# A change to a kernel

A Trainium2 kernel in raw Bass. Each change is traced through the code before it is run; then its result is given, and at the end why.

## The inputs

From the reference program:

~~~python
D_MODEL = 1024
BATCH = 1
SEQ = 256
DEPTH = 1
DEC_BATCH = 1
DEC_SEQ = 1024
PAST_LEN = 128
SSD_D_INNER = 1024
SSD_HEAD_DIM = 64
SSD_N_HEADS = SSD_D_INNER // SSD_HEAD_DIM
SSD_N_GROUPS = 2
SSD_D_STATE = 64
SSD_CONV = 5
SSD_CHUNK = 128
SSD_CONV_DIM = SSD_D_INNER + 2 * SSD_N_GROUPS * SSD_D_STATE
ATTN_HEADS = 8
ATTN_HEAD_DIM = 64
ATTN_V_DIM = 2 * ATTN_HEAD_DIM
ATTN_QK_WIDTH = ATTN_HEADS * 2 * ATTN_HEAD_DIM
ATTN_V_WIDTH = ATTN_HEADS * ATTN_V_DIM
Q_BLOCK = 128
REL_BUCKETS = 32
REL_MAX_DIST = 128
PEER_N_KEYS = 128
PEER_N_EXPERTS = PEER_N_KEYS * PEER_N_KEYS
PEER_HEADS = 8
PEER_D_KEY = 128
PEER_TOPK = 16
PEER_TOKEN_BLOCK = 128
IN_WIDTH = SSD_D_INNER + SSD_CONV_DIM + 2 * SSD_N_HEADS + 2 * ATTN_QK_WIDTH + ATTN_V_WIDTH + 2 * D_MODEL
EPS = 1e-6
kernel_name = "hybrid_ssd_diffattn_peer_encoder"
~~~

The reference program's inputs, by name, type and shape:

~~~text
x_prompt: float32 [1, 256, 1024]
x_sample: float32 [1, 1024, 1024]
rel_bias: float32 [32, 8]
norm1_gain: float32 [1, 1024]
w_in: float32 [1, 1024, 7456]
conv_w: float32 [1, 5, 1, 1280]
conv_b: float32 [1, 1280]
dt_bias_f: float32 [1, 16]
dt_bias_b: float32 [1, 16]
a_log_f: float32 [1, 16]
a_log_b: float32 [1, 16]
d_skip: float32 [1, 16]
ssd_norm_gain: float32 [1, 1024]
w_ssd_proj: float32 [1, 1024, 1024]
q_norm_gain: float32 [1, 64]
k_norm_gain: float32 [1, 64]
lambda_q1: float32 [1, 64]
lambda_k1: float32 [1, 64]
lambda_q2: float32 [1, 64]
lambda_k2: float32 [1, 64]
subln_gain: float32 [1, 128]
w_attn_proj: float32 [1, 1024, 1024]
w_out: float32 [1, 1024, 1024]
norm2_gain: float32 [1, 1024]
peer_w_q: float32 [1, 1024, 1024]
peer_sub_keys: float32 [1, 2, 128, 64]
peer_u: float32 [1, 16384, 1024]
peer_v: float32 [1, 16384, 1024]
~~~

## The kernel

This version passes the check below. Parts that the changes do not touch are left out, as marked.

~~~python
import math
from contextlib import ExitStack
import concourse.bass as bass
from concourse import mybir
F32 = mybir.dt.float32
U32 = mybir.dt.uint32
ALU = mybir.AluOpType
ACT = mybir.ActivationFunctionType
AX = mybir.AxisListType
P = 128
D = 1024
DC = D // P
PROMPT, SAMPLE = 256, 1024
T = PROMPT + SAMPLE
# ... lines 15 to 19 left out
HEADS, HD = 8, 64
CONV = 5
CONV_TILES = 10
ROW_Z, ROW_XBC, ROW_Q, ROW_K, ROW_GS, ROW_GA = 0, 1024, 2304, 3328, 4352, 5376
PROJ_TILES = 50
KEYS, TOPK, PHEADS = 128, 16, 8
REL, REL_MAX = 32, 128
GB = 3
GT = GB * P
TD = T - GT
DB = TD // P
LAM_INIT = 0.8 - 0.6 * math.exp(-0.3 * 0)
class Chain:
    def __init__(self, eng, sem, base=0):
        self.eng, self.sem, self.n = eng, sem, base
    def step(self, ins):
        ins.then_inc(self.sem, 1)
        self.n += 1
    def settle(self):
        self.eng.wait_ge(self.sem, self.n)
# ... lines 40 to 42 left out
class Consts:
# ... lines 44 to 48 left out
    def software_semaphore(self, name):
# ... lines 50 to 54 left out
def constants(nc, ctx):
# ... lines 56 to 60 left out
    shaped = ctx.enter_context(nc.semaphore("c_shaped"))
    with nc.Block() as block:
        @block.gpsimd
        def _(pool):
            pool.memset(c.ones[:], 1.0).then_inc(filled, 1)
            pool.wait_ge(filled, 1)
            pool.affine_select(out=c.ident[:], in_=c.ones[:], compare_op=ALU.is_equal, fill=0.0, base=0,
                               pattern=[[-1, P]], channel_multiplier=1).then_inc(shaped, 1)
            pool.affine_select(out=c.exchange[:], in_=c.ones[:], compare_op=ALU.is_equal, fill=0.0, base=1 - P,
                               pattern=[[1, P]], channel_multiplier=1).then_inc(shaped, 1)
            pool.wait_ge(shaped, 2)
    return c
def project(nc, c, x, gain1, w_feat, w_v, w_dt, feat, v_tok, dt_tok):
    with ExitStack() as ctx:
        sb = lambda n, s, d=F32: ctx.enter_context(nc.sbuf_tensor(n, s, d))
        sem = c.semaphore
        FR = mybir.dt.float32r
        PASSES = ((0, 0), (0, 1), (1, 0))
        x_in = [sb(f"x_in{b}", [P, D]) for b in range(2)]
# ... lines 80 to 91 left out
        turned = [ctx.enter_context(nc.psum_tensor(f"turned{b}", [P, 4, P], F32)) for b in range(2)]
# ... lines 93 to 97 left out
        xt_done, x_hi, x_lo = sem("p_xt_done"), sem("p_x_hi"), sem("p_x_lo")
# ... lines 99 to 103 left out
        stored = [c.software_semaphore(f"p_stored{b}") for b in range(2)]
# ... lines 105 to 110 left out
        with nc.Block() as block:
            @block.sync
            def _(sp):
# ... lines 114 to 121 left out
                def load_v(k):
                    b = v_piece_of(k) % 2
                    sp.wait_ge(w_lo, v_piece_of(k) - 1)
                    sp.dma_start(raw[b][:], w_v[:, k, :]).then_inc(raw_in[b], 16)
# ... lines 126 to 270 left out
            def _(pool):
                def part_lo(piece, b, hi, lo):
                    pool.wait_ge(w_hi, piece + 1)
                    nc.gpsimd.tensor_tensor(lo, raw[b][:], hi.bitcast(F32), ALU.subtract).then_inc(w_lo, 1)
                def x_part_lo(n):
                    for q in range(2):
                        at = (slice(None), slice(4 * q, 4 * q + 4), slice(n * P, (n + 1) * P))
# ... lines 278 to 313 left out
def ssd(nc, c, feat, dt_tok, conv_w, conv_b, vec32, d_col, gain, yn_feat):
    QUADS, C4 = 4, 4 * SSD_HD
    EB = 4
    PADW = 2 * (CONV - 1) + T
    CONVW = PADW - (CONV - 1)
# ... lines 319 to 325 left out
    with ExitStack() as ctx:
        sb = lambda n, s, d=F32: ctx.enter_context(nc.sbuf_tensor(n, s, d))
        ps = lambda n, s: ctx.enter_context(nc.psum_tensor(n, s, F32))
        sem = c.semaphore
        upto, since = sb("upto", [P, P]), sb("since", [P, P])
        after, before = sb("after", [P, P]), sb("before", [P, P])
# ... lines 332 to 362 left out
        py = [ps(f"py{b}", [P, 512]) for b in range(2)]
# ... lines 364 to 369 left out
        x_in, z_in = sem("s_x_in"), sem("s_z_in")
# ... lines 371 to 384 left out
        with nc.Block() as block:
# ... lines 386 to 528 left out
            def _(pe):
# ... lines 530 to 541 left out
                for k in range(2 * TB):
                    g, ch = k // TB, k % TB
                    rows = slice(64 * g, 64 * g + 64)
# ... lines 545 to 604 left out
            def _(dve):
# ... lines 606 to 609 left out
                def conv(j, tile, chain, done):
                    for k in range(CONV):
                        src, wk = xpad[j][:, k:k + CONVW], cw[:, tile, k:k + 1]
# ... lines 613 to 621 left out
                def tap(q, j, k):
                    src, wk = xpad[j][:, k:k + CONVW], cw[:, bass.ds(2 * q + j, 1), k:k + 1].rearrange("p a b -> p (a b)")
# ... lines 624 to 671 left out
                base = dq.n
# ... lines 673 to 759 left out
def attention(nc, c, feat, v_tok, rel_bias, bucket_hot, q_gain, k_gain, lam_vecs, sub_gain, o_feat):
# ... lines 761 to 780 left out
    EB = 5
# ... lines 782 to 784 left out
    with ExitStack() as ctx:
        sb = lambda n, s, d=F32: ctx.enter_context(nc.sbuf_tensor(n, s, d))
        ps = lambda n, s: ctx.enter_context(nc.psum_tensor(n, s, F32))
        sem = c.semaphore
# ... lines 789 to 795 left out
        FR = mybir.dt.float32r
# ... lines 797 to 842 left out
        with nc.Block() as block:
            @block.sync
            def _(sp):
# ... lines 846 to 856 left out
                for h in range(HEADS):
# ... lines 858 to 863 left out
                    def load_v(j):
                        t0, n = SEQS[j]
                        sp.dma_start(vh[j][:], v_tok[t0:t0 + n, h * P:(h + 1) * P].rearrange("(c p) n -> p c n", p=P)).then_inc(v_in[j], 16)
# ... lines 867 to 883 left out
            def _(pool):
# ... lines 885 to 893 left out
                pool.affine_select(out=pick.rearrange("r j (a b) -> r j a b", a=2), in_=pick.rearrange("r j (a b) -> r j a b", a=2),
                                   compare_op=ALU.not_equal, fill=1.0, base=0, pattern=[[-2, 16], [-1, 2], [0, 64]],
                                   channel_multiplier=1)
                pool.affine_select(out=pick_o[:], in_=pick_o[:], compare_op=ALU.not_equal, fill=1.0, base=0,
                                   pattern=[[-1, HEADS], [0, P]], channel_multiplier=1).then_inc(pool_c, 1)
# ... lines 899 to 992 left out
            def _(pe):
# ... lines 994 to 1019 left out
                def scores(n, h):
                    q0, k0, keys = blocks[n][:3]
                    kn = min(512, keys)
                    for s in range(0, keys, 512):
                        for m in range(2):
                            rows = slice(64 * m, 64 * m + 64)
# ... lines 1026 to 1101 left out
            def _(dve):
# ... lines 1103 to 1133 left out
                def add_bias(n, h, odd):
                    b, keys, at = n % EB, blocks[n][2], blocks[n][3]
# ... lines 1136 to 1197 left out
def mix(nc, c, x, feat, yn_feat, o_feat, w_ssd, w_attn, w_out, gain2, h_tok, hn_tok, mixed):
    FR = mybir.dt.float32r
    PASSES = ((0, 0), (0, 1), (1, 0))
    NT = 2 * DC
    with ExitStack() as ctx:
        sb = lambda n, s, d=F32: ctx.enter_context(nc.sbuf_tensor(n, s, d))
        sem = c.semaphore
        src = [sb(f"mx_src{j}", [P, DC, T], FR) for j in range(2)]
        piece = [sb(f"mx_piece{b}", [P, T]) for b in range(2)]
# ... lines 1207 to 1216 left out
        turned = [ctx.enter_context(nc.psum_tensor(f"mx_turned{b}", [P, 4, P], F32)) for b in range(2)]
# ... lines 1218 to 1223 left out
        src_hi, src_lo, w_hi, w_lo, src_used = (sem(f"m_{n}") for n in ("src_hi", "src_lo", "w_hi", "w_lo", "src_used"))
        tile_done, sig_done, gated = sem("m_tile_done"), sem("m_sig_done"), sem("m_gated")
        x_in = [c.software_semaphore(f"m_x_in{b}") for b in range(2)]
# ... lines 1227 to 1231 left out
        with nc.Block() as block:
            @block.sync
            def _(sp):
                def load_piece(k):
                    if k >= 2:
                        sp.wait_ge(src_lo, k - 1)
                    rows = (yn_feat, o_feat)[k // DC][k % DC * P:(k % DC + 1) * P, :]
                    sp.dma_start(piece[k % 2][:], rows).then_inc(piece_in[k % 2], 16)
# ... lines 1240 to 1243 left out
                def load_gate(n):
# ... lines 1245 to 1248 left out
                    row = (ROW_GS, ROW_GA)[n // DC] + n % DC * P
                    sp.dma_start(gate[n % 2][:], feat[row:row + P, :]).then_inc(gate_in[n % 2], 16)
# ... lines 1251 to 1261 left out
                for n in range(2, NT):
# ... lines 1263 to 1266 left out
                    if n == DC:
                        for k in range(DC + 2, NT):
# ... lines 1269 to 1275 left out
                with sp.Fori(2, TB // 2) as i:
                    for b in range(2):
                        sp.wait_ge(h_done, 2 * i + b + 1)
                        sp.dma_start(h_tok[bass.ds((2 * i + b) * P, P), :], xb[b]).then_inc(h_stored[b], 16)
                for b in range(2):
                    sp.wait_ge(h_stored[b], 16 * (TB // 2))
# ... lines 1282 to 1303 stand in the diff
                with pool.Fori(1, TB // 2) as i:
                    for b in range(2):
                        pool.wait_ge(h_stored[b], 16 * i)
                        pool.wait_ge(hn_done, 2 * i + b - 1)
                        pool.dma_start(xb[b], x[bass.ds((2 * i + b) * P, P), :]).then_inc(x_in[b], 16)
            @block.scalar
            def _(act):
                def piece_hi(k):
# ... lines 1312 to 1314 left out
                    nc.scalar.activation(src[0][:, k % DC, :], piece[k % 2][:], ACT.Copy).then_inc(src_hi, 1)
                def part_hi(n):
# ... lines 1317 to 1319 left out
                    nc.scalar.activation(whole(w[n % 2][0]), raw[n % 2][:], ACT.Copy).then_inc(w_hi, 1)
# ... lines 1321 to 1341 left out
            def _(pe):
                def tile(n, b, by_piece=None, last_use=False):
# ... lines 1344 to 1346 left out
                    for k in range(DC):
                        if by_piece is not None:
                            pe.wait_ge(src_lo, by_piece + k + 1)
# ... lines 1350 to 1367 left out
                def turn(n):
                    b = n % 2
                    pe.wait_ge(hn_done, n + 1)
                    for q in range(2):
                        pe.wait_ge(xn2_done, 2 * n)
                        for j in range(4):
                            last = nc.tensor.transpose(turned[q][:, j, :], hn[b][:, (4 * q + j) * P:(4 * q + j + 1) * P], c.ident[:])
# ... lines 1375 to 1384 left out
                    if n:
                        turn(n - 1)
# ... lines 1387 to 1393 stand in the diff
                    if n < DC:
                        nc.vector.tensor_tensor(mixed[:, n, :], accf[n % 2][:, 0:T], g, ALU.mult).then_inc(gated, 1)
                    else:
                        nc.vector.tensor_tensor(g, accf[n % 2][:, 0:T], g, ALU.mult).then_inc(gated, 1)
                        dve.wait_ge(gated, n + 1)
                        nc.vector.tensor_tensor(mixed[:, n - DC, :], mixed[:, n - DC, :], g, ALU.add).then_inc(mixed_done, 1)
                dve.wait_ge(g2_in, 16)
                def normalise(i, b):
                    n = 2 * i + b
                    dve.wait_ge(h_sum, n + 1)
                    dve.wait_ge(x_in[b], 16 * (i + 1))
                    nc.vector.tensor_tensor(xb[b], accf[b][:, 0:D], xb[b], ALU.add).then_inc(h_done, 1)
                    dve.wait_ge(sq_done, n + 1)
                    nc.vector.tensor_scalar(rt[:, b:b + 1], ms[:, b:b + 1], 1.0 / D, EPS, ALU.mult, ALU.add).then_inc(ms_done, 1)
# ... lines 1408 to 1412 left out
                    for q in range(2):
                        dve.wait_ge(hn_turned, 2 * n + q + 1)
                        nc.vector.tensor_tensor(mixed[:, 4 * q:4 * q + 4, bass.ds(n * P, P)], turned[q][:],
                                                g2[:, 4 * q:4 * q + 4].unsqueeze(2).broadcast_to([P, 4, P]),
# ... lines 1417 to 1421 left out
                dve.wait_ge(hn_stored[0], 32)
                with dve.Fori(2, TB // 2) as i:
# ... lines 1424 to 1433 stand in the diff
        sem = c.semaphore
        wq = sb("r_wq", [P, DC, D])
        key = sb("r_key", [P, KEYS])
        qb = sb("r_q", [P, PHEADS, P])
        cut = sb("r_cut", [P, 16, KEYS])
        top = sb("r_top", [P, 16, TOPK])
        topi = sb("r_topi", [P, 16, TOPK], U32)
        topf = sb("r_topf", [P, 16, TOPK])
        cand = sb("r_cand", [P, PHEADS, CANDS])
# ... lines 1443 to 1451 stand in the diff
        gsum = sb("r_gsum", [P, PHEADS])
        pace = sb("r_pace", [P, 32])
        out = sb("r_out", [P, 3, T])
        pq = ps("r_pq", [P, PHEADS, P])
# ... lines 1456 to 1458 left out
        w_in = [sem(f"r_w_in{j}") for j in range(PHEADS // 2)]
        rank_done, q_done, q_copied, sc_done, sc_read = (sem(f"r_{n}") for n in ("rank", "q_done", "q_copied", "sc_done", "sc_read"))
        dve_q, dve_f, pos_done, gate_done = (sem(f"r_{n}") for n in ("dve_q", "dve_f", "pos_done", "gate_done"))
        marked, folded, pick_done = ([sem(f"r_{n}{j}") for j in range(2)] for n in ("marked", "folded", "pick_done"))
        shift_done, exp_done, turned, kept, stored = (sem(f"r_{n}") for n in ("shift_done", "exp_done", "turned", "kept", "stored"))
        with nc.Block() as block:
            @block.sync
            def _(sp):
                for h in range(PHEADS):
                    sp.dma_start(wq[:, :, h * P:(h + 1) * P], w_q[:, :, h * P:(h + 1) * P]).then_inc(w_in[h // 2], 16)
                sp.dma_start(key[:], keys).then_inc(key_in, 16)
                for k in range(DC):
                    sp.dma_start(xn2_feat[k * P:(k + 1) * P, :], xn[:, k, :]).then_inc(stored, 16)
                sp.wait_ge(kept, TB)
                sp.dma_start(routed, out[:]).then_inc(stored, 16)
# ... lines 1474 to 1484 stand in the diff
                                                ALU.mult).then_inc(folded[j], 1)
                        for fold in range(4):
                            width = TOPK >> (fold + 1)
                            pool.wait_ge(folded[j], 4 * n + fold + 1)
                            if width > 1:
                                nc.gpsimd.tensor_tensor(hit[j][:, :, 0:width], hit[j][:, :, 0:width], hit[j][:, :, width:2 * width],
                                                        ALU.add).then_inc(folded[j], 1)
                            else:
                                pool.wait_ge(turned, n)
                                nc.gpsimd.tensor_tensor(pick[j][:].unsqueeze(2), hit[j][:, :, 0:1], hit[j][:, :, 1:2],
                                                        ALU.add).then_inc(pick_done[j], 1)
            @block.scalar
            def _(act):
                def keep_queries(n):
                    act.wait_ge(q_done, n + 1)
                    act.wait_ge(sc_done, n)
                    nc.scalar.activation(qb[:], pq[:], ACT.Copy).then_inc(q_copied, 1)
                def gates_and_keys(n):
                    act.wait_ge(shift_done, n + 1)
                    nc.scalar.activation(gate[:], gate[:], ACT.Exp).then_inc(exp_done, 1)
                    act.wait_ge(turned, n + 1)
                    nc.scalar.activation(out[:, :, bass.ds(n * P, P)], pt[:], ACT.Copy).then_inc(kept, 1)
# ... lines 1507 to 1512 left out
            def _(pe):
# ... lines 1514 to 1530 left out
                def turn(n):
# ... lines 1532 to 1536 left out
                    last.then_inc(turned, 1)
# ... lines 1538 to 1549 left out
            def _(dve):
                dve.wait_ge(rank_done, 1)
                PER = 12
                def finish(n):
                    dve.wait_ge(exp_done, n + 1)
                    nc.vector.tensor_reduce(gsum[:], gate[:], AX.X, ALU.add).then_inc(dve_f, 1)
# ... lines 1556 to 1563 left out
                def block_of(n, more):
# ... lines 1565 to 1568 left out
                    def step(ins):
                        ins.then_inc(dve_q, 1)
                        links[0] += 1
                    def settle():
                        dve.wait_ge(dve_q, n * PER + links[0])
                        beat()
                    def top16(rows, val, idx, src, cut_, after_max, after_first):
# ... lines 1576 to 1580 left out
                        for j in range(rows):
                            nc.vector.max_index(idx[:, j, 0:8], val[:, j, 0:8], src[:, j, :])
                            ins = nc.vector.match_replace(cut_[:, j, :], val[:, j, 0:8], src[:, j, :], -3e38)
                        step(ins)
                        settle()
                        after_first()
                        for j in range(rows):
                            ins = nc.vector.max(val[:, j, 8:16], cut_[:, j, :])
                        step(ins)
                        settle()
                        for j in range(rows):
                            ins = nc.vector.max_index(idx[:, j, 8:16], val[:, j, 8:16], cut_[:, j, :])
                        step(ins)
                    dve.wait_ge(sc_done, n + 1)
                    if more:
# ... lines 1596 to 1602 stand in the diff
                    dve.wait_ge(dve_q, n * PER + links[0])
                    for j in range(2):
                        dve.wait_ge(pick_done[j], n)
# ... lines 1606 to 1634 stand in the diff
                    block_of(n, True)
                with dve.Fori(GB + 1, TB) as n:
                    block_of(n, True)
                finish(TB - 1)
def spread_gates(nc, c, routed, gates):
    GRP = 4
    RING = 4
# ... lines 1642 to 1648 left out
    with ExitStack() as ctx:
        sb = lambda n, s, d=F32: ctx.enter_context(nc.sbuf_tensor(n, s, d))
        sem = c.semaphore
# ... lines 1652 to 1655 left out
        first = [sb(f"g_first{b}", [P, GRP, KEYS]) for b in range(RING)]
# ... lines 1657 to 1663 left out
        marked = [sem(f"g_marked{b}") for b in range(RING)]
# ... lines 1665 to 1669 left out
        with nc.Block() as block:
            @block.gpsimd
            def _(pool):
                pool.iota(key[:], pattern=[[1, KEYS]], base=0, channel_multiplier=0,
                          allow_small_or_imprecise_dtypes=True).then_inc(key_done, 1)
                pool.wait_ge(key_done, 1)
                pool.wait_ge(negated, 1)
                def stage(n):
                    if n >= STAGES:
                        pool.wait_ge(marked[RING - 1], n - STAGES + 1)
# ... lines 1680 to 1682 left out
                def mark_last(n):
                    pool.wait_ge(staged, n + 1)
                    for p in range(RING):
                        if n:
                            pool.wait_ge(summed[p], n)
                        at = p * GRP + GRP - 1
# ... lines 1689 to 1711 left out
            def _(dve):
# ... lines 1713 to 1717 left out
                with dve.Fori(0, DB * ROUNDS // STAGES) as i:
                    for h in range(STAGES):
                        n = STAGES * i + h
                        dve.wait_ge(staged, n + 1)
                        for p in range(RING):
# ... lines 1723 to 1725 left out
                            for j in range(1 if p < ACT_GROUPS else 0, GRP - 1):
                                at = p * GRP + j
# ... lines 1728 to 1743 left out
            def _(act):
                def mark(n, g):
# ... lines 1746 to 1748 left out
                    at = p * GRP
# ... lines 1750 to 1757 left out
                def keep(n, b, j, g):
# ... lines 1759 to 1761 left out
                    nc.scalar.activation(dst, acc[p].rearrange("a t b -> a b t"), ACT.Copy).then_inc(kept[p], 1)
# ... lines 1763 to 1782 left out
def experts(nc, c, xn2_feat, h_tok, hn_tok, gates, gain2_row, expert_tok, gate_tok, u_exp, v_exp, u_rows, y):
    FR = mybir.dt.float32r
# ... lines 1785 to 1793 left out
    RB = 6
    TOK_ROWS = GB * KEYS
    TURN = TOK_ROWS // (2 * RB)
# ... lines 1797 to 1799 left out
    with ExitStack() as ctx:
        sb = lambda n, s, d=F32: ctx.enter_context(nc.sbuf_tensor(n, s, d))
        ps = lambda n, s: ctx.enter_context(nc.psum_tensor(n, s, F32))
        sem = c.semaphore
        xs = [sb(f"e_x{j}", [P, DC, TD], FR) for j in range(2)]
# ... lines 1805 to 1808 left out
        g = [sb(f"e_g{b}", [P, TD]) for b in range(2)]
        act_h = sb("e_act", [P, TD])
        w = [[sb(f"e_w{b}{j}", [P, TD], FR) for j in range(2)] for b in range(2)]
        row = [sb(f"e_row{m}", [P, D]) for m in range(RB)]
        tok = sb("e_tok", [P, GB, D])
        dots = [sb(f"e_dots{b}", [P, RB]) for b in range(2)]
        slot = sb("e_slot", [P, TOK_ROWS])
# ... lines 1816 to 1822 stand in the diff
        g_in = [sem(f"e_g_in{b}") for b in range(2)]
        u_hi, u_lo, v_hi, v_lo = sem("e_u_hi"), sem("e_u_lo"), sem("e_v_hi"), sem("e_v_lo")
        h_done, gelu_done = sem("e_h_done"), sem("e_gelu_done")
# ... lines 1826 to 1828 left out
        row_in = [c.software_semaphore(f"e_row_in{m}") for m in range(RB)]
# ... lines 1830 to 1833 left out
        with nc.Block() as block:
            @block.sync
            def _(sp):
                def load_u(k):
                    sp.dma_start(u_raw[:], u_exp[bass.ds(k, 1)].rearrange("a p n -> (a p) n")).then_inc(u_in, 16)
                def load_v(k):
                    sp.dma_start(v_raw[:], v_exp[bass.ds(k, 1)].rearrange("a p n -> (a p) n")).then_inc(v_in, 16)
# ... lines 1841 to 1863 stand in the diff
                    load_v(2 * p + 2)
                    sp.wait_ge(wt_done, NQ * p + 3)
                    load_g(2 * p + 2, 0)
                    sp.wait_ge(u_lo, 2 * p + 3)
# ... lines 1868 to 1874 stand in the diff
                with sp.Fori(TURN, PAIRS - 1) as p:
                    ahead(p)
                sp.wait_ge(v_lo, 2 * PAIRS - 1)
                load_v(2 * PAIRS - 1)
                sp.wait_ge(row_used, 2 * TOK_ROWS)
                sp.dma_start(y[0:GT, :].rearrange("(c p) n -> p c n", p=P), tok[:]).then_inc(y_out, 16)
                for n in range(DB):
# ... lines 1882 to 1885 left out
                    sp.dma_start(y[GT + n * P:GT + (n + 1) * P, :], acc[:, n, :]).then_inc(y_out, 16)
                sp.wait_ge(y_out, 16 * (DB + 1))
            @block.scalar
            def _(act):
                def split_u(k, b):
                    act.wait_ge(u_in, 16 * (k + 1))
                    nc.scalar.activation(whole(u[b][0]), u_raw[:], ACT.Copy).then_inc(u_hi, 1)
                def split_v(p, odd, b):
                    act.wait_ge(v_in, 16 * (2 * p + b + 1))
                    nc.scalar.activation(v[2 * odd + b][0][:], v_raw[:], ACT.Copy).then_inc(v_hi, 1)
# ... lines 1896 to 1902 stand in the diff
                        if q in (1, 3):
                            act.wait_ge(w_lo, NQ * p + q)
                        elif not first:
                            act.wait_ge(w_lo, NQ * (p - 1) + (2 if q == 0 else 4))
                        nc.scalar.activation(act_h[:, t0:t0 + tn], ph[q % 2][:, 0:tn], ACT.Gelu).then_inc(gelu_done, 1)
                        if s == 1 and more:
                            split_u(2 * p + 2 + b, b)
                        act.wait_ge(wt_done, NQ * p + q + 1)
                        if not first:
                            act.wait_ge(o_done, OT * (p - 1) + (NEAR if s == 0 else OT))
# ... lines 1913 to 1923 stand in the diff
                    for odd in range(2):
                        period(2 * i + odd, odd)
                act.wait_ge(dots_kept, 2 * TURN)
                nc.scalar.activation(slot[:], slot[:], ACT.Gelu).then_inc(slot_gelu, 1)
                with act.Fori(TURN // 2, PAIRS // 2 - 1) as i:
                    for odd in range(2):
                        period(2 * i + odd, odd)
# ... lines 1931 to 1933 left out
            def _(pool):
                def rest_u(k):
                    b = k % 2
                    pool.wait_ge(u_hi, k + 1)
                    nc.gpsimd.tensor_tensor(whole(u[b][1]), u_raw[:], whole(u[b][0]).bitcast(F32), ALU.subtract).then_inc(u_lo, 1)
                def rest_v(k):
                    hi, lo = v[k % 4]
                    pool.wait_ge(v_hi, k + 1)
                    nc.gpsimd.tensor_tensor(lo[:], v_raw[:], hi[:].bitcast(F32), ALU.subtract).then_inc(v_lo, 1)
                def fetch(r):
                    if r >= 2 * TOK_ROWS:
                        return
                    if r >= RB:
                        pool.wait_ge(row_used, r - RB + 1)
                    slot, n = r % TOK_ROWS // GB, r % GB
# ... lines 1949 to 1961 stand in the diff
                    for r in range(3, 10):
                        fetch(r0 + r)
                    if p + 1 < PAIRS:
                        rest_u(2 * p + 2)
# ... lines 1966 to 1968 left out
            def _(pe):
                def first_product(p, q, terms, first):
                    b, s = QUARTERS[q]
                    t0, tn = SPAN[s]
                    for i in terms:
                        kk, (j, m) = i // 3, ((0, 0), (0, 1), (1, 0))[i % 3]
                        if first and q == 0 and i % 3 == 0:
                            pe.wait_ge(x_lo, kk + 1)
# ... lines 1977 to 1980 left out
                def second_product(p, t, odd, first, last):
                    blk, half = t // 2, t % 2
                    if t == 0:
                        pe.wait_ge(v_lo, 2 * p + 2)
# ... lines 1985 to 2000 left out
                def quarter(p, q, odd, tiles, chunks, first, last=False):
# ... lines 2002 to 2017 left out
                    assert done == 3 * DC
                def period(p, odd, first=False, last=False):
                    quarter(p, 0, odd, ((1, 7), (1, 8), (1, 9)), (4, 14, 6), first, last)
                    quarter(p, 1, odd, ((1, 10), (1, 11), (1, 12)), (8, 8, 8), first, last)
                    quarter(p, 2, odd, ((1, 13), (0, 0), (0, 1), (0, 2)), (4, 16, 2, 2), first, last)
                    if not last:
                        quarter(p, 3, odd, ((0, 3), (0, 4), (0, 5), (0, 6)), (6, 6, 6, 6), first)
                period(0, 0, first=True)
                period(1, 1)
                with pe.Fori(1, PAIRS // 2) as i:
                    for odd in range(2):
                        period(2 * i + odd, odd)
                period(PAIRS, 0, last=True)
            @block.vector
# ... lines 2032 to 2038 stand in the diff
                    nc.vector.tensor_tensor(tok[:, n, :], tok[:, n, :], row[0][:], ALU.mult).then_inc(tok_scaled, 1)
                def weights(p, q):
                    b, s = QUARTERS[q]
                    t0, tn = SPAN[s]
                    a = act_h[:, t0:t0 + tn]
                    if s == 0:
                        dve.wait_ge(g_in[b], 16 * (p + 1))
                    dve.wait_ge(gelu_done, NQ * p + q + 1)
                    nc.vector.tensor_tensor(a, a, g[b][:, t0:t0 + tn], ALU.mult).then_inc(wt_done, 1)
                def rest(p, q):
                    b, s = QUARTERS[q]
                    t0, tn = SPAN[s]
                    dve.wait_ge(w_hi, NQ * p + q + 1)
                    nc.vector.tensor_tensor(w[b][1][:, t0:t0 + tn], act_h[:, t0:t0 + tn], w[b][0][:, t0:t0 + tn].bitcast(F32),
                                            ALU.subtract).then_inc(w_lo, 1)
                def add_output(p, t, first=False):
# ... lines 2055 to 2060 left out
                    nc.vector.tensor_tensor(a, a, po[ring(t) % ORING][:], ALU.add).then_inc(o_added, 1)
                def dot(p, r):
                    m = r % RB
                    dve.wait_ge(row_in[m], 16 * (2 * p + r // RB + 1))
                    nc.vector.scalar_tensor_tensor(out=row[m][:], in0=row[m][:], scalar=1.0, in1=tok[:, m % GB, :],
                                                   op0=ALU.mult, op1=ALU.mult, accum_out=dots[r // RB][:, m:m + 1]).then_inc(row_used, 1)
                    if m == RB - 1:
                        dve.wait_ge(row_used, 2 * RB * p + r + 1)
                        nc.vector.tensor_copy(slot[:, bass.ds(2 * RB * p + r + 1 - RB, RB)], dots[r // RB][:]).then_inc(dots_kept, 1)
                def blend(p, r):
                    m = r % RB
                    dve.wait_ge(row_in[m], 16 * (2 * p + r // RB + 1))
                    dve.wait_ge(row_used, 2 * RB * p + r - GB + 1)
                    nc.vector.scalar_tensor_tensor(out=tok[:, m % GB, :], in0=row[m][:],
                                                   scalar=slot[:, bass.ds(2 * RB * (p - TURN) + r, 1)], in1=tok[:, m % GB, :],
                                                   op0=ALU.mult, op1=ALU.add).then_inc(row_used, 1)
# ... lines 2077 to 2082 left out
                def period(p, first=False, second=False, blending=False, turning=False, last=False):
# ... lines 2084 to 2096 left out
                                add_output(p, t, first)
                    if not first:
                        weights(p - 1, 3)
# ... lines 2100 to 2105 stand in the diff
                    outputs(1, 6)
                    row_work(1)
# ... lines 2108 to 2124 stand in the diff
                    outputs(1, 13)
                    row_work(9)
                    outputs(0, 0, 1)
                    if not last:
                        weights(p, 2)
                    row_work(10)
                    if not last:
                        rest(p, 2)
# ... lines 2133 to 2143 left out
                for half in range(2):
                    a = acc[:, HELD, half * HALF:(half + 1) * HALF]
                    dve.wait_ge(o_done, (PAIRS - 1) * OT + 2 * HELD + half + 1)
                    nc.vector.tensor_tensor(a, a, held[:, half * HALF:(half + 1) * HALF], ALU.add).then_inc(o_held, 1)
def encoder_block(nc, a, y):
# ... lines 2149 to 2153 left out
    h_tok, xn2_feat = scratch("h_tok_dram", (T, D)), scratch("xn2_feat_dram", (D, T))
# ... lines 2155 to 2178 left out
def rows(w):
# ... lines 2180 to 2184 left out
    first = (0, 1, 2, 3, 4, 5, 6, 7, 8, 12, 16, 23, 32, 46, 64, 91)
# ... lines 2186 to 2237 left out
~~~

## The check

Each version is built for the chip and then run in the instruction-level simulator with its race detector on. The run must end, and the outputs must be finite and agree with the reference within bounds. A version can fail by a data race, a semaphore race, a deadlock, NaN or inf, wrong values, a read of memory that it has not written, or a refusal by the build. The simulator fills memory that was never written with NaN and refuses most reads of bytes that still belong to an earlier tile.

## Change 1, to the kernel above

~~~diff
--- before.py
+++ after.py
@@ -1282,22 +1282,12 @@
                     sp.wait_ge(hn_stored[b], 16 * ((GB + 1 - b) // 2))
             @block.gpsimd
             def _(pool):
-                def piece_lo(k):
-                    pool.wait_ge(src_hi, k + 1)
-                    nc.gpsimd.tensor_tensor(src[1][:, k % DC, :], piece[k % 2][:], src[0][:, k % DC, :].bitcast(F32),
-                                            ALU.subtract).then_inc(src_lo, 1)
                 def part_lo(n):
                     pool.wait_ge(w_hi, n + 1)
                     b = n % 2
                     nc.gpsimd.tensor_tensor(whole(w[b][1]), raw[b][:], whole(w[b][0]).bitcast(F32), ALU.subtract).then_inc(w_lo, 1)
-                part_lo(0)
-                for k in range(DC):
-                    piece_lo(k)
-                for n in range(NT - 1):
-                    part_lo(n + 1)
-                    if n == DC - 1:
-                        for k in range(DC, NT):
-                            piece_lo(k)
+                for n in range(NT):
+                    part_lo(n)
                 for b in range(2):
                     pool.wait_ge(src_lo, NT)
                     pool.dma_start(xb[b], x[b * P:(b + 1) * P, :]).then_inc(x_in[b], 16)
@@ -1387,7 +1377,16 @@
                 turn(TB - 1)
             @block.vector
             def _(dve):
+                def piece_lo(k):
+                    dve.wait_ge(src_hi, k + 1)
+                    nc.vector.tensor_tensor(src[1][:, k % DC, :], piece[k % 2][:], src[0][:, k % DC, :].bitcast(F32),
+                                            ALU.subtract).then_inc(src_lo, 1)
+                for k in range(DC):
+                    piece_lo(k)
                 for n in range(NT):
+                    if n == DC - 1:
+                        for k in range(DC, NT):
+                            piece_lo(k)
                     dve.wait_ge(tile_done, n + 1)
                     dve.wait_ge(sig_done, n + 1)
                     g = gate[n % 2][:]
@@ -1424,10 +1423,10 @@
                     for b in range(2):
                         normalise(i, b)
 def route(nc, c, xn, w_q, keys, routed, xn2_feat, expert_tok, gate_tok):
-    SLOTS, WIDE, NARROW = PHEADS * TOPK, 4, 4
-    assert (WIDE + 1) * (NARROW + 1) > TOPK
-    SPLIT = WIDE * TOPK
-    CANDS = SPLIT + (TOPK - WIDE) * NARROW
+    SLOTS = PHEADS * TOPK
+    RUNS = ((0, 1, 0, 16), (1, 3, 16, 8), (4, 4, 40, 4), (8, 8, 56, 1))
+    CANDS = 64
+    assert all((a0 + 1) * (bn + 1) > TOPK for a0, _, _, bn in RUNS) and TOPK == 16
     with ExitStack() as ctx:
         sb = lambda n, s, d=F32: ctx.enter_context(nc.sbuf_tensor(n, s, d))
         ps = lambda n, s: ctx.enter_context(nc.psum_tensor(n, s, F32))
@@ -1443,9 +1442,9 @@
         ccut = sb("r_ccut", [P, PHEADS, CANDS])
         best = sb("r_best", [P, PHEADS, TOPK])
         pos = sb("r_pos", [P, PHEADS, TOPK], U32)
-        posi = [sb(f"r_posi{j}", [P, SLOTS], U32) for j in range(4)]
-        posf = [sb(f"r_posf{j}", [P, SLOTS]) for j in range(3)]
-        rank = sb("r_rank", [P, TOPK])
+        posi = [sb(f"r_posi{j}", [P, SLOTS], U32) for j in range(2)]
+        posf = [sb(f"r_posf{j}", [P, SLOTS]) for j in range(4)]
+        rank, begins = sb("r_rank", [P, TOPK]), sb("r_begins", [P, TOPK])
         hit = [sb(f"r_hit{j}", [P, SLOTS, TOPK]) for j in range(2)]
         pick = [sb(f"r_pick{j}", [P, SLOTS]) for j in range(2)]
         gate = sb("r_gate", [P, PHEADS, TOPK])
@@ -1474,11 +1473,14 @@
                 sp.wait_ge(stored, 16 * (DC + 1))
             @block.gpsimd
             def _(pool):
+                for a0, an, at, bn in RUNS:
+                    pool.iota(begins[:, a0:a0 + an], pattern=[[bn, an]], base=at, channel_multiplier=0,
+                              allow_small_or_imprecise_dtypes=True)
                 pool.iota(rank[:], pattern=[[1, TOPK]], base=0, channel_multiplier=0,
                           allow_small_or_imprecise_dtypes=True).then_inc(rank_done, 1)
                 pool.wait_ge(rank_done, 1)
                 with pool.Fori(0, TB) as n:
-                    for j, rows in ((1, slice(8, 16)), (0, slice(0, 8))):
+                    for j, rows in ((0, slice(0, 8)), (1, slice(8, 16))):
                         pool.wait_ge(marked[j], n + 1)
                         h4 = hit[j].rearrange("p (h s) r -> p h s r", h=PHEADS)
                         nc.gpsimd.tensor_tensor(h4, h4, topf[:, rows, :].unsqueeze(2).broadcast_to([P, PHEADS, TOPK, TOPK]),
@@ -1596,7 +1598,7 @@
                         dve.wait_ge(dve_q, n * PER)
                     beat()
                     top16(16, top, topi, psc, cut, lambda: finish(n - 1) if more else None, lambda: beat().then_inc(sc_read, 1))
-                    for a0, an, at, bn in ((0, WIDE, 0, TOPK), (WIDE, TOPK - WIDE, SPLIT, NARROW)):
+                    for a0, an, at, bn in RUNS:
                         nc.vector.tensor_tensor(cand[:, :, at:at + an * bn].rearrange("p h (a b) -> p h a b", a=an),
                                                 top[:, 0:8, a0:a0 + an].unsqueeze(3).broadcast_to([P, PHEADS, an, bn]),
                                                 top[:, 8:16, 0:bn].unsqueeze(2).broadcast_to([P, PHEADS, an, bn]), ALU.add)
@@ -1606,29 +1608,35 @@
                     if isinstance(n, int) and 1 <= n <= GB:
                         nc.vector.scalar_tensor_tensor(out=expert_tok[:, n - 1, :], in0=pick[1][:], scalar=float(KEYS), in1=pick[0][:],
                                                        op0=ALU.mult, op1=ALU.add)
-                    step(nc.vector.tensor_copy(topf[:], topi[:]))
+                    nc.vector.tensor_copy(topf[:, 8:16, :], topi[:, 8:16, :])
+                    nc.vector.tensor_copy(topf[:, 0:8, 0:1], topi[:, 0:8, 0:1])
+                    step(nc.vector.scalar_tensor_tensor(out=topf[:, 0:8, 1:TOPK], in0=topi[:, 0:8, 1:TOPK], scalar=1.0,
+                                                        in1=topi[:, 0:8, 0:TOPK - 1], op0=ALU.mult, op1=ALU.subtract))
                     settle()
                     top16(PHEADS, best, pos, cand, ccut, lambda: None, lambda: None)
                     settle()
                     posr = pos.rearrange("p h s -> p (h s)")
-                    for j, (by, op) in enumerate(((4, ALU.logical_shift_right), (2, ALU.logical_shift_right),
-                                                  (3, ALU.bitwise_and), (12, ALU.bitwise_and))):
-                        ins = nc.vector.tensor_scalar(posi[j][:], posr, by, None, op)
-                    step(ins)
-                    step(nc.vector.tensor_copy(posf[2][:], posr))
-                    dve.wait_ge(turned, n)
+                    for j, by in enumerate((7, 3)):
+                        nc.vector.tensor_scalar(posi[j][:], posr, by, None, ALU.bitwise_and)
+                    step(nc.vector.tensor_copy(posf[0][:], posr))
+                    if n >= 2:
+                        dve.wait_ge(turned, n - 1)
                     nc.vector.tensor_tensor(gate[:], best[:], best[:, :, 0:1].broadcast_to([P, PHEADS, TOPK]),
                                             ALU.subtract).then_inc(shift_done, 1)
                     settle()
-                    nc.vector.scalar_tensor_tensor(out=posf[0][:], in0=posi[1][:], scalar=-12.0, in1=posi[0][:], op0=ALU.add, op1=ALU.max)
-                    step(nc.vector.scalar_tensor_tensor(out=posf[1][:], in0=posf[2][:], scalar=float(SPLIT), in1=posi[3][:],
-                                                        op0=ALU.is_lt, op1=ALU.mult))
+                    nc.vector.tensor_tensor(hit[0][:], begins[:].unsqueeze(1).broadcast_to([P, SLOTS, TOPK]),
+                                            posf[0][:].unsqueeze(2).broadcast_to([P, SLOTS, TOPK]), ALU.is_le).then_inc(marked[0], 1)
+                    for j, (below, of) in enumerate(((16, posf[0]), (40, posi[0]), (56, posi[1]))):
+                        ins = nc.vector.scalar_tensor_tensor(out=posf[1 + j][:], in0=posf[0][:], scalar=float(below), in1=of[:],
+                                                             op0=ALU.is_lt, op1=ALU.mult)
+                    step(ins)
                     settle()
-                    nc.vector.tensor_tensor(posf[1][:], posf[1][:], posi[2][:], ALU.add).then_inc(pos_done, 1)
+                    step(nc.vector.tensor_tensor(posf[1][:], posf[1][:], posf[2][:], ALU.max))
+                    settle()
+                    nc.vector.tensor_tensor(posf[1][:], posf[1][:], posf[3][:], ALU.max).then_inc(pos_done, 1)
                     dve.wait_ge(pos_done, n + 1)
-                    for j in (1, 0):
-                        nc.vector.tensor_tensor(hit[j][:], rank[:].unsqueeze(1).broadcast_to([P, SLOTS, TOPK]),
-                                                posf[j][:].unsqueeze(2).broadcast_to([P, SLOTS, TOPK]), ALU.is_equal).then_inc(marked[j], 1)
+                    nc.vector.tensor_tensor(hit[1][:], rank[:].unsqueeze(1).broadcast_to([P, SLOTS, TOPK]),
+                                            posf[1][:].unsqueeze(2).broadcast_to([P, SLOTS, TOPK]), ALU.is_equal).then_inc(marked[1], 1)
                     assert links[0] == PER, links
                 block_of(0, False)
                 for n in range(1, GB + 1):
@@ -1816,7 +1824,9 @@
         ph = [ps(f"e_ph{b}", [P, 512]) for b in range(2)]
         held = ps("e_held", [P, D])
         po = [ps(f"e_po{q}", [P, HALF]) for q in range(ORING)]
-        x_in = [sem(f"e_x_in{b}") for b in range(2)]
+        landing = [t[:, 0:TD] for t in (g[0], g[1], *row[1:RB], act_h)]
+        assert len(landing) == DC
+        x_in = [sem(f"e_x_in{k}") for k in range(DC)]
         x_hi, x_lo = sem("e_x_hi"), sem("e_x_lo")
         h_in = [sem(f"e_h_in{s}") for s in range(2)]
         u_in, v_in = sem("e_u_in"), sem("e_v_in")
@@ -1841,23 +1851,24 @@
                 def load_g(k, b):
                     sp.dma_start(g[b][:], gates[bass.ds(k, 1)].rearrange("a p n -> (a p) n")).then_inc(g_in[b], 16)
                 load_u(0)
-                for k in range(DC):
-                    if k >= 2:
-                        sp.wait_ge(x_lo, k - 1)
-                    sp.dma_start(g[k % 2][:], xn2_feat[k * P:(k + 1) * P, GT:]).then_inc(x_in[k % 2], 16)
+                for k in range(0, DC, 2):
+                    sp.dma_start(landing[k], xn2_feat[k * P:(k + 1) * P, GT:]).then_inc(x_in[k], 16)
                 sp.dma_start(tok[:], hn_tok.rearrange("(c p) n -> p c n", p=P)).then_inc(tok_in, 16)
                 sp.dma_start(row[0][:], gain2_row.broadcast_to([P, D])).then_inc(gain_in, 16)
                 sp.wait_ge(u_lo, 1)
                 load_u(1)
-                sp.wait_ge(x_lo, DC)
+                load_v(0)
+                sp.wait_ge(x_lo, 2)
                 for b in range(2):
                     load_g(b, b)
-                load_v(0)
+                sp.wait_ge(v_lo, 1)
+                load_v(1)
                 for s, (lo, n) in enumerate(((0, NEAR // 2), (NEAR // 2, DB - NEAR // 2))):
                     sp.dma_start(acc[:, lo:lo + n, :], h_tok[GT + lo * P:GT + (lo + n) * P, :].rearrange("(c p) n -> p c n", p=P)).then_inc(h_in[s], 16)
-                def ahead(p):
-                    sp.wait_ge(v_lo, 2 * p + 1)
-                    load_v(2 * p + 1)
+                def ahead(p, first=False):
+                    if not first:
+                        sp.wait_ge(v_lo, 2 * p + 1)
+                        load_v(2 * p + 1)
                     sp.wait_ge(u_lo, 2 * p + 2)
                     load_u(2 * p + 2)
                     sp.wait_ge(v_lo, 2 * p + 2)
@@ -1868,7 +1879,8 @@
                     load_u(2 * p + 3)
                     sp.wait_ge(wt_done, NQ * p + 4)
                     load_g(2 * p + 3, 1)
-                with sp.Fori(0, TURN) as p:
+                ahead(0, first=True)
+                with sp.Fori(1, TURN) as p:
                     ahead(p)
                 sp.wait_ge(row_used, TOK_ROWS)
                 sp.dma_start(tok[:], h_tok[0:GT, :].rearrange("(c p) n -> p c n", p=P)).then_inc(tok_in, 16)
@@ -1896,7 +1908,7 @@
                 def period(p, odd, first=False, more=True):
                     if not first:
                         act.wait_ge(o_done, OT * (p - 1))
-                    split_v(p, odd, 0)
+                        split_v(p, odd, 0)
                     for q, (b, s) in enumerate(QUARTERS):
                         t0, tn = SPAN[s]
                         act.wait_ge(h_done, NQ * p + q + 1)
@@ -1913,11 +1925,15 @@
                         nc.scalar.activation(w[b][0][:, t0:t0 + tn], act_h[:, t0:t0 + tn], ACT.Copy).then_inc(w_hi, 1)
                         if q == 0:
                             split_v(p, odd, 1)
+                for k in range(1, DC, 2):
+                    act.dma_start(landing[k], xn2_feat[k * P:(k + 1) * P, GT:]).then_inc(x_in[k], 16)
                 split_u(0, 0)
                 for k in range(DC):
-                    act.wait_ge(x_in[k % 2], 16 * (k // 2 + 1))
-                    nc.scalar.activation(xs[0][:, k, :], g[k % 2][:], ACT.Copy).then_inc(x_hi, 1)
-                split_u(1, 1)
+                    act.wait_ge(x_in[k], 16)
+                    nc.scalar.activation(xs[0][:, k, :], landing[k], ACT.Copy).then_inc(x_hi, 1)
+                    if k == DC - 3:
+                        split_u(1, 1)
+                split_v(0, 0, 0)
                 period(0, 0, first=True)
                 period(1, 1)
                 with act.Fori(1, TURN // 2) as i:
@@ -1949,13 +1965,16 @@
                     pool.indirect_dma_start(out=row[r % RB][:], out_offset=None, in_=u_rows if r < TOK_ROWS else v_rows,
                                             in_offset=bass.IndirectOffsetOnAxis(ap=expert_tok[:, n, slot:slot + 1], axis=0)).then_inc(row_in[r % RB], 16)
                 rest_u(0)
+                rest_u(1)
+                rest_v(0)
                 pool.wait_ge(tok_scaled, GB)
                 for r in range(RB):
                     fetch(r)
                 for p in range(PAIRS):
                     r0 = (2 * p + 1) * RB
-                    rest_u(2 * p + 1)
-                    rest_v(2 * p)
+                    if p:
+                        rest_u(2 * p + 1)
+                        rest_v(2 * p)
                     for r in range(0, 3):
                         fetch(r0 + r)
                     rest_v(2 * p + 1)
@@ -2032,7 +2051,7 @@
             def _(dve):
                 for k in range(DC):
                     dve.wait_ge(x_hi, k + 1)
-                    nc.vector.tensor_tensor(xs[1][:, k, :], g[k % 2][:], xs[0][:, k, :].bitcast(F32), ALU.subtract).then_inc(x_lo, 1)
+                    nc.vector.tensor_tensor(xs[1][:, k, :], landing[k], xs[0][:, k, :].bitcast(F32), ALU.subtract).then_inc(x_lo, 1)
                 dve.wait_ge(tok_in, 16)
                 dve.wait_ge(gain_in, 16)
                 for n in range(GB):
@@ -2100,6 +2119,10 @@
                         if turning:
                             rest(p - 1, 3)
                             weigh_slots()
+                    if first:
+                        for q in range(2):
+                            weights(p, q)
+                            rest(p, q)
                     row_work(0)
                     if not first and not turning:
                         rest(p - 1, 3)
@@ -2108,17 +2131,17 @@
                     outputs(1, 7)
                     row_work(2)
                     outputs(1, 8)
-                    if not last:
+                    if not last and not first:
                         weights(p, 0)
                     row_work(3)
-                    if not last:
+                    if not last and not first:
                         rest(p, 0)
                     outputs(1, 9)
                     row_work(4, 5, 6)
-                    if not last:
+                    if not last and not first:
                         weights(p, 1)
                     row_work(7)
-                    if not last:
+                    if not last and not first:
                         rest(p, 1)
                     outputs(1, 12)
                     row_work(8)
~~~

### Trace

Step 1, the hunks in order.
- mix, pool: `piece_lo` removed; `part_lo(n)` runs for 16 tiles. Touches `src[1]`, `piece`, `src_lo`.
- mix, vector: `piece_lo(0..7)` before the tile loop, `piece_lo(8..15)` at n == 7.
- route, constants: `RUNS`, `CANDS = 64`.
- route, buffers: two `posi`, four `posf`, new `begins` [P,16].
- route, pool: four iotas into `begins`; fold order becomes 0, 1.
- route, vector: candidate loop over `RUNS`; `topf` rows 0:8 become differences; `wait_ge(turned, n)` becomes `if n >= 2: wait_ge(turned, n - 1)`; `hit[0]` is a threshold compare; `posf[1]` is a max of three.
- experts: `landing` over `g`, `row[1..5]`, `act_h`; eight `x_in`; `load_v` and `load_g` reordered; `ahead(0, first=True)`; ACT issues odd x loads; `split_v`, `split_u`, `rest_u`, `rest_v` earlier; `weights` and `rest` of quarters 0 and 1 moved to the front of the first period.

Step 2, mix. Can vector stall at n = 7? `piece_lo(8)` waits `src_hi` 9, which depends on ACT after PE has used the first source. Vector has already gated tiles 0 to 6, so `gated` is 7. Tile 7 writes `accf[1]`, last read at tile 5, and tile 8 writes `accf[0]`, last read at tile 6. Pool no longer waits for pieces. SP reloads a piece behind `src_lo` k-1, now raised by vector in queue order. ACT's own order lies in lines 1321 to 1341, left out. Nothing printed makes a cycle. Pool's `wait_ge(src_lo, NT)` still stands before `xb` is filled.

Step 3, candidates. Run sizes are 16, 24, 16 and 8, so 64. Pairs with (a+1)(b+1) <= 16 need b <= 15 at a=0, b <= 7 at a=1, b <= 2 at a=4, b = 0 from a=8; all are kept. The assert gives 17, 18, 25, 18, all above 16. The last run's view is [P,8,8,1] on both inputs and output. Shapes agree.

Step 4, decoding. `begins` is 0, 16, 24, 32, 40, 44, 48, 52, 56..63. For pos 45, `begins <= pos` holds for a = 0..5, and the differences telescope to `topi[5]`. For b: pos < 16 gives max(pos, pos&7, pos&3) = pos; pos 29 gives 5, which is 29-24; pos 45 gives 45&3 = 1, which is 45-44; pos 60 gives 0. The arithmetic is right.

Step 5, is `begins` ready? Only the `rank` iota increments `rank_done`. The Trainium skill's tensor engine page calls GPSIMD strict FIFO per Q7 core, and the GPSIMD page completes an instruction only when all eight cores are done and writes have drained. Each core therefore finishes its `begins` work before its share of `rank`. `dve.wait_ge(rank_done, 1)` closes it.

Step 6, the count PER = 12. The shown part of `top16` has three steps, and its head is left out. The replaced block had four `step` calls (topf, posi, posf[2], posf[1]). The new one has topf, posf[0], the three selects, and the first max: four. The assert is undisturbed. Each reader has a `settle` or `pos_done` in front.

Step 7, `topf`, `hit` and `pick` reuse. `dve.wait_ge(pick_done[j], n)` for both j stands before `topf` is rewritten, so pool's folds of block n-1 are finished. `hit[0]` and `hit[1]` come later still.

Step 8, the weakened `turned` wait. What does it guard? The next line writes `gate`, a single buffer `sb("r_gate", ...)`. `turn(m)` on PE ends with `last.then_inc(turned, 1)`, so `turned >= n` means `turn(n-1)` is complete, and `turned >= n-1` means only `turn(n-2)` is. With n = 1, no wait exists at all; with n = 2 the wait is 1, so `turn(0)`; with n = 5 it is 4, so `turn(3)`. The gates of block n-1 are normalised in `finish(n-1)`, which runs inside block n, and are then transposed in `turn(n-1)`. Lines 1556 to 1563 and 1532 to 1536 are left out, but ACT copies the three-plane `pt` to `out[:, :, ...]` after that turn, and the printed buffers offer `gate` beside the two `pick` planes as the third source.

Step 9, does another wait order `turn(n-1)` before the write? Between `finish(n-1)` and the `gate` write, vector waits on its own `dve_q` and on `pick_done[j] >= n`. The final fold of block n-1 waits `pool.wait_ge(turned, n)` with pool's n being n-1, so it gives `turned >= n-1`, exactly the new value and no more. `sc_done >= n+1` comes before `finish(n-1)`, so it cannot follow a turn that needs that finish. `exp_done >= n` follows ACT's `gates_and_keys(n-2)` at best. No path reaches `turn(n-1)`. Vector's subtract into `gate` for block n and PE's read of `gate` for block n-1 are unordered; the second `top16` lends time but no order.

Step 10, `if n >= 2` with a `Fori` value. The neighbouring code guards a comparison with `isinstance(n, int)`. Whether the loop value's comparison is usable as a truth value is builder behaviour not shown. If it counts as true, the wait is emitted; no refusal is established.

Step 11, experts landing. 2 + 5 + 1 = 8 tiles of 896 columns, inside rows of 1024. `row[1..5]` are refilled by `fetch` only after `tok_scaled` 3, which vector raises after its eight subtractions. `g` is reloaded after `x_lo` 2, covering landing 0 and 1. `act_h` is landing 7; Gelu waits `h_done`, and PE waits `x_lo` up to 8. All are closed.

Step 12, experts progress. Pool's `rest_u(1)` needs `split_u(1,1)` at k = 5, fed by `load_u(1)` after `u_lo` 1. `rest_v(0)` needs ACT's `split_v(0,0,0)`, fed by an unconditional `load_v(0)`. SP's `v_lo` 1 then frees `load_v(1)`, which ACT's `split_v(0,0,1)` needs. In the early `weights(0,1)`, Gelu waits `w_lo` 1 from `rest(0,0)`, just before it on vector. A `split_u(2,...)` needs `load_u(2)` behind `u_lo` 2, raised before pool's fetches. No wait there depends on `row_used`, so the later `row_work(0)` causes no cycle.

Step 13, weighing. The decode, counts and expert prologue hold up. The gate buffer lost its guard: the write of block n can meet the transpose of block n-1, with no semaphore path between them, on every block from n = 1. A race detector should report it before values are compared. The remaining doubt is that the lines naming PE's gate operand are not printed, and that the loop-value comparison could be refused. The forecast is a data race on `gate`.

Verdict before the run: it fails with a data race (chance of passing: 22 in 100).

### Result

The version failed with a data race.

~~~text
RaceCondition: Single-core race (core 0)
WRITE(r_gate) without proper synchronization with prior op READ(r_gate) which is PE instruction #8059, but this WRITE is only synchronized with PE instructions through #7992.
Prior Instruction I-9194 :  PE Matmult out=[dt.float32@r_pt_set+256:[[384, 128], [1, 128]]] in=[dt.float32@ident_set:[[128, 128], [1, 128]], dt.float32@r_gate_set:[[128, 128], [1, 128]]] start_tensor_calc=True stop_tensor_calc=True is_transpose=True tile_size=(128, 128) tile_position=(0, 0)  update:S[r_turned]++1
Current Instruction I-9560 : DVE TensorTensor out=[dt.float32@r_gate_set:[[128, 128], [1, 128]]] in=[dt.float32@r_best_set:[[128, 128], [1, 128]], dt.float32@r_best_set:[[128, 128], [16, 8], [0, 16]]] op=AluOpType.subtract  update:S[r_shift_done]++1
~~~

## Trying a fix

Step 8 found it: the vector subtract writing `r_gate` (I-9560) races with the PE transpose reading `r_gate` (I-9194, #8059), since `wait_ge(turned, n - 1)` covers PE only through #7992. The write needs `turned` at `n`, which is `turn(n - 1)` complete, for every block.

~~~diff
--- before.py
+++ after.py
@@ -1620,6 +1620,5 @@
                         nc.vector.tensor_scalar(posi[j][:], posr, by, None, ALU.bitwise_and)
                     step(nc.vector.tensor_copy(posf[0][:], posr))
-                    if n >= 2:
-                        dve.wait_ge(turned, n - 1)
+                    dve.wait_ge(turned, n)
                     nc.vector.tensor_tensor(gate[:], best[:], best[:, :, 0:1].broadcast_to([P, PHEADS, TOPK]),
                                             ALU.subtract).then_inc(shift_done, 1)
~~~

The transpose that reads `gate` carries the `turned` increment, so count `n` puts block n-1's read before the write, block 1 included. The passing kernel held this wait between the same `finish(n - 1)` and subtract, and pool's fold of block n-1 needs only `turned` n-1, so no cycle appears. `PER` is untouched. The main risk is a later fault in the experts prologue, which this run had probably not reached. Chance of passing: 83 in 100.

The patched version passed the check.

The pass confirms the restored order, a cure for the race; it was not run on a chip. The patch takes back one part of change 1, the lowered `turned` wait, and keeps the rest; the overlap of block n-1's gate transpose with block n's write, which it removes, was the race itself. No run tested each of the other hunks alone. "covers PE only through #7992" is not established: the message gives the reach of all the vector's waits, and at n = 1 the `turned` wait was not issued at all.

## Why change 1 failed

The write of a single buffer that is rewritten every block must be ordered after the last read of the block just before, by that reader's semaphore or by another path that follows the same read. Here `gate` has one copy, no other path follows that read, and the kernel before change 1 kept `dve.wait_ge(turned, n)` in front of the write. The increment sits on the last transpose itself, so the count proves the read finished. A chip is exposed too: the Trainium skill's architecture page calls unsynchronised access to the same memory a real hazard.

The trace in hindsight. The trace's forecast was right, and for the right cause. Step 8 decided it, by turning `turned >= n-1` into completed turns; step 9 excluded the other paths, and its pool count is correct. One detail is false and changes nothing: step 12 calls `load_v(0)` unconditional, but it stands behind `sp.wait_ge(u_lo, 1)` in SP's queue. That wait needs `load_u(0)`, which SP issues first, then ACT's `split_u(0, 0)` and pool's `rest_u(0)`, and neither of these needs `load_v(0)`, so it closes no cycle.

Step 8 took `gate` as PE's operand without seeing lines 1532 to 1536; the message confirms it. Step 10's doubt is settled: the version was built and simulated, so `if n >= 2` was not refused. Step 2 rested partly on the unseen ACT order, and step 6 on the unseen head of `top16`. The patched version differs by that one wait alone, so the simulator accepts the mix, decoding, count and expert prologue changes together.

To carry over. When a change lowers a wait's count, count how many copies of the guarded buffer exist: with a single copy rewritten each block, the write of block n must come after the last read of block n-1, and any other wait offered in its place must be traced back to that same read.
